# A change to a kernel

A Trainium2 kernel in raw Bass. Each change is traced through the code before it is run; then its result is given, and at the end why.

## The inputs

From the reference program:

~~~python
D_MODEL = 1024
BATCH = 1
SEQ = 256
DEPTH = 1
RMS_EPS = 1e-6
NEG_INF = -1e30
POOL_WIDTH = D_MODEL // 2
POOL_WINDOWS = (2, 4, 8, 16)
POOL_GROUPS = len(POOL_WINDOWS)
POOL_GW = POOL_WIDTH // POOL_GROUPS
RWKV_HEAD_DIM = 64
RWKV_WIDTH = D_MODEL // 2
RWKV_HEADS = RWKV_WIDTH // RWKV_HEAD_DIM
DECAY_LORA = 32
AAA_LORA = 32
GATE_LORA = 96
RWKV_GN_EPS = 64e-5
NSA_HEAD_DIM = 64
NSA_WIDTH = D_MODEL
NSA_HEADS = NSA_WIDTH // NSA_HEAD_DIM
NSA_KV_HEADS = 4
NSA_GROUP = NSA_HEADS // NSA_KV_HEADS
NSA_KV_WIDTH = NSA_KV_HEADS * NSA_HEAD_DIM
N_NSA_BRANCHES = 3
CMP_BLOCK = 32
CMP_STRIDE = 16
CMP_HIDDEN = 256
SLC_BLOCK = 64
N_SELECT = 8
WINDOW = 512
NSA_Q_BLOCK = 64
FORCE_BONUS = 1e3
N_BUCKETS = 32
MAX_EXACT = 16
MAX_DISTANCE = 128
N_BRANCHES = 3
POOL_COLS = POOL_WIDTH
RWKV_COLS = 3 * RWKV_WIDTH + DECAY_LORA + AAA_LORA + GATE_LORA
NSA_COLS = NSA_WIDTH + 2 * N_NSA_BRANCHES * NSA_KV_WIDTH + N_NSA_BRANCHES * NSA_HEADS
N_GROUPS = 4
EXPERTS_PER_GROUP = 8
~~~

The reference program's inputs, by name, type and shape:

~~~text
x: float32 [1, 256, 1024]
rel_bias: float32 [32, 16]
norm_mix: float32 [1, 1024]
w_in: float32 [1, 1024, 4816]
pool_w: float32 [1, 4, 128, 128]
pool_scale: float32 [1, 512]
rw_mu: float32 [1, 1696]
rw_w0: float32 [1, 512]
rw_w_up: float32 [1, 32, 512]
rw_a0: float32 [1, 512]
rw_a_up: float32 [1, 32, 512]
rw_g_up: float32 [1, 96, 512]
rw_k_k: float32 [1, 512]
rw_k_a: float32 [1, 512]
rw_r_k: float32 [1, 8, 64]
rw_gn_w: float32 [1, 512]
rw_gn_b: float32 [1, 512]
cmp_pos_k: float32 [1, 32, 64]
cmp_w1_k: float32 [1, 2048, 256]
cmp_w2_k: float32 [1, 256, 64]
cmp_pos_v: float32 [1, 32, 64]
cmp_w1_v: float32 [1, 2048, 256]
cmp_w2_v: float32 [1, 256, 64]
w_branch: float32 [1, 2048, 1024]
w_merge: float32 [1, 1024, 3072]
b_merge: float32 [1, 3072]
w_out: float32 [1, 1024, 1024]
norm_ffn: float32 [1, 1024]
w_router_grp: float32 [1, 1024, 4]
b_router_grp: float32 [1, 4]
w_router_exp: float32 [1, 1024, 32]
b_router_exp: float32 [1, 32]
w_exp_gate: float32 [1, 32, 1024, 256]
w_exp_up: float32 [1, 32, 1024, 256]
w_exp_down: float32 [1, 32, 256, 1024]
norm_final: float32 [1024]
~~~

## The kernel

This version passes the check below. Parts that the changes do not touch are left out, as marked.

~~~python
import math
from contextlib import ExitStack
import numpy as np
import concourse.bass as bass
from concourse import mybir
F32 = mybir.dt.float32
ALU = mybir.AluOpType
ACT = mybir.ActivationFunctionType
AXX = mybir.AxisListType.X
P = 128
D = 1024
S = 256
NT = S // P
KD = D // P
PW = 512
RW = 512
RH = 8
NH, NG = 16, 4
DH = 64
NCMP, CSTRIDE, CBLOCK = 15, 16, 32
NB = 32
E, EPG, NGRP = 32, 8, 4
DE = 256
CH = 64
NCH = S // CH
NEG = -1.0e30
FAR = 3.0e38
DECAY = math.exp(-0.5)
GELU_C = math.sqrt(2.0 / math.pi)
SLOT = 2048
RING = 12
FRING = 4
C_LORA = 0
C_POOL = 1
C_K, C_R, C_V = 3, 5, 7
C_KC, C_VC = 9, 10
C_Q = (11, 12, 17, 18)
C_W1K, C_W1V = 13, 15
C_KS, C_KW, C_VS, C_VW = 19, 20, 21, 22
C_GATE = 23
C_BRANCH = 35
C_OUT = 43
C_ROUTER = 47
NFRONT = 48
GANG = 4
NGANG = E // GANG
CAP = 32
GCH = 12
NCHUNK = NGANG * GCH
HALVES = ((0, 512), (512, 512))
LAST = ((0, 512), (512, 256), (768, 256))
BY_NSA = (5, 8, 9, 10, 12)
BY_RWKV = (6, 13, 14, 15, 16, 22)
BY_BRANCH = (4, 7, 11, 17, 18)
BY_MERGE = (19, 20)
EARLY = BY_NSA + BY_RWKV + BY_BRANCH + BY_MERGE
ORDER = EARLY + tuple(range(FRING)) + (21,)
NSLOT = len(ORDER)
NWORK = 34 * S + 392
LOW = 8 * S + 296
def slot_of(c):
    return ORDER[c % NSLOT]
def uses_of(c):
    return c // NSLOT + 1 + (NFRONT // FRING if slot_of(c) < FRING else 0)
RWKV_STEPS = []
# ... lines 66 to 70 left out
BRANCHES = (2, 0, 1)
UNITS = [(_g, _u) for _g in range(NG) for _u in range(6)]
BEFORE = 4
DURING = BEFORE + NG + len(UNITS)
NGATE = 12
GATE_SLOTS = (3, 3, 3, 3, 3, 4, 4, 2, 2, 1)
NEARLY = len(GATE_SLOTS)
# ... lines 78 to 80 left out
def columns(parts):
    at, out = 0, {}
    for name, n in parts:
        out[name] = (at, at + n)
        at += n
    return out, at
PARAMS, NPARAMS = columns([
# ... lines 88 to 91 left out
CONSTS, NCONSTS = columns([
# ... lines 93 to 95 left out
LEAD_PARAMS = PARAMS["g_mix"][0]
LEAD_CONSTS = CONSTS["ones"][0]
LATE_CONSTS = CONSTS["headsum"][0]
NDEAD = 2 * SLOT
def t5_bucket(dist):
    n = np.maximum(dist, 0)
    nf = np.maximum(n, 1).astype(np.float32)
    large = 16 + (np.log(nf / np.float32(16)) / np.float32(math.log(8)) * np.float32(16)).astype(np.int32)
    return np.where(n < 16, n, np.minimum(large, NB - 1))
def constants():
    c = np.zeros((P, NCONSTS), np.float32)
    def put(name, a):
        lo, hi = CONSTS[name]
        c[:a.shape[0], lo:hi] = a.reshape(a.shape[0], hi - lo)
# ... lines 110 to 113 left out
    before, upto = sc < tc, sc <= tc
# ... lines 115 to 130 left out
def build_layer(nc, x, params, consts, front, experts, g_final, out, bias_rows):
    ctx = ExitStack()
    with ctx:
        def sb(name, shape):
            return ctx.enter_context(nc.sbuf_tensor(name, shape, F32))
        def sem(name):
            return ctx.enter_context(nc.semaphore(name))
        def like(ap, shape):
            return ap.to_broadcast(shape)
        ring = sb("ring", [P, RING * SLOT])
        table = sb("table", [P, LATE_CONSTS + NDEAD + NPARAMS - LEAD_PARAMS])
        con = table[:, 0:NCONSTS]
        par = table[:, LATE_CONSTS + NDEAD - LEAD_PARAMS:]
        dead = table[:, LATE_CONSTS:LATE_CONSTS + NDEAD]
        tok = sb("tok", [P, NT, D])
# ... lines 146 to 163 left out
        def pr(name, rows=P):
            lo, hi = PARAMS[name]
            return par[0:rows, lo:hi]
        def cn(name, rows=P):
            lo, hi = CONSTS[name]
            return con[0:rows, lo:hi]
        ident = cn("ident")
# ... lines 171 to 216 left out
        def room(n):
            nonlocal spot
            spot += n
            return arf[:, spot - n:spot]
# ... lines 221 to 236 left out
        crowd = ctx.enter_context(nc.sbuf_tensor("crowd", [P, 1], mybir.dt.int32))
        halves = small[:, 192:224]
        rtf = work[:, 8 * S + 2 * E:LOW]
        rt_at, _ = columns([("lg", 72), ("gh", 8), ("ge", 8), ("h1", 64), ("h2", 64), ("gm", 2), ("m1", 2), ("m2", 2),
                            ("tmp", 2), ("w1", 2), ("w2", 2)])
        def rt(name):
            lo, hi = rt_at[name]
            return rtf[:, lo:hi] if hi - lo == 2 else rtf[:, lo:hi].rearrange("p (i n) -> p i n", i=2)
# ... lines 245 to 247 left out
        def store(n):
            return ring[:, n * SLOT:(n + 1) * SLOT] if n < RING else xslot[n - RING]
# ... lines 250 to 253 left out
        bank = [ctx.enter_context(nc.psum_tensor(f"bank{b}", [P, 512], F32)) for b in range(8)]
# ... lines 255 to 258 left out
        bank_free = [sem(f"bank_free{b}") for b in range(8)]
        names = [
# ... lines 261 to 275 left out
            "moe_ready", "member_ready", "crowd_ready", "sel_ready", "wsel_ready", "dense_chain", "gath_ready",
            "ghid_ready", "final_ready", "hT2_ready", "gains_ready", "gains_spread", "gfin_ready", "late_loaded1", "late_loaded2", "squared", "last_copied", "last_total", "last_in", "last_root", "front_gained", "front_scaled", "dve_chain"]
        q = {n: sem(n) for n in names}
        def ordinal():
            seen = {}
            def nth(b):
                seen[b] = seen.get(b, -1) + 1
                return seen[b]
            return nth
        plan = {}
        nth = ordinal()
        def hand(name, b):
            assert name not in plan
            plan[name] = (b, nth(b))
# ... lines 290 to 310 left out
        def hand_early(step):
# ... lines 312 to 314 left out
            if kind == "turn":
                hand(f"tok{i}0", 5), hand(f"tok{i}1", 6)
            elif kind == "finish":
                hand(f"gup{i}", 6 if i else 7)
# ... lines 319 to 328 left out
        def hand_late(step):
# ... lines 330 to 332 left out
            if kind == "turn":
                hand(f"tok{i}2", 7), hand(f"atok{i}", 5)
            elif kind == "finish":
                hand(f"yT{i}", 5)
# ... lines 337 to 346 left out
        def hand_after(step):
            if step is None:
                return
            kind, i, which = step
            if kind == "products":
                hand(f"A{i}10", 7), hand(f"A{i}11", 5)
            elif kind == "local":
                hand(f"y{i}0", 6), hand(f"y{i}1", 7)
# ... lines 355 to 361 left out
        def gate_share(s):
            j = 0
            while s >= GATE_SLOTS[j]:
                s -= GATE_SLOTS[j]
                j += 1
            lo, hi = [2 * KD * t // GATE_SLOTS[j] for t in (s, s + 1)]
            return range(2 * KD * j + lo, 2 * KD * j + hi)
        def gates_done(s):
            return [x // (2 * KD) for x in gate_share(s) if x % (2 * KD) == 2 * KD - 1] if s >= 0 else []
        def hand_gates(s):
            for x in gate_share(s):
                if x % (2 * KD) == 0:
                    j = x // (2 * KD)
                    hand(f"mg{j}", 5 if j in (7, 9) else 4)
# ... lines 376 to 403 left out
        hand("places", 5)
        before_loop = [nth(b) for b in range(8)]
        def full(eng, name):
            b, n = plan[name]
            eng.wait_ge(bank_full[b], n + 1)
            return bank[b]
        def chainer(eng, own):
            count = {}
            def chain(ins, name=None, hold=True):
                name = name or own
                count[name] = count.get(name, 0) + 1
                ins.then_inc(q[name], 1)
                if hold:
                    eng.wait_ge(q[name], count[name])
            chain.count = count
            return chain
        block = ctx.enter_context(nc.Block())
        @block.sync
        def _(sp):
            xt = x.rearrange("(i p) d -> p i d", p=P)
            sp.dma_start(tok[:, 0, :], xt[:, 0, :]).then_inc(q["x_loaded0"], 16)
            sp.dma_start(tok[:, 1, :], xt[:, 1, :]).then_inc(q["x_loaded1"], 16)
            sp.dma_start(con[:, 0:LEAD_CONSTS], consts[:, 0:LEAD_CONSTS]).then_inc(q["lead_loaded"], 16)
            sp.dma_start(par[:, LEAD_PARAMS:], params[:, LEAD_PARAMS:]).then_inc(q["lead_loaded"], 16)
            for s in range(FRING):
                if s == FRING // 2:
                    sp.dma_start(con[:, LEAD_CONSTS:], consts[:, LEAD_CONSTS:]).then_inc(q["small_loaded"], 16)
                    sp.dma_start(par[:, 0:LEAD_PARAMS], params[:, 0:LEAD_PARAMS]).then_inc(q["small_loaded"], 16)
                sp.dma_start(ring[:, s * SLOT:(s + 1) * SLOT], front[s]).then_inc(loaded[s], 16)
# ... lines 433 to 462 left out
        def _(pe):
            def begin(name):
                b, n = plan[name]
                if n:
                    pe.wait_ge(bank_free[b], n)
                return bank[b]
            def end(ins, name):
                ins.then_inc(bank_full[plan[name][0]], 1)
            def chunk(n):
                pe.wait_ge(loaded[n % FRING], 16 * (n // FRING + 1))
                return ring[:, (n % FRING) * SLOT:(n % FRING + 1) * SLOT]
            owed = [0]
            def pe_take():
                owed[0] += 1
            def first(ins):
                if owed[0]:
                    ins.then_inc(taken, owed[0])
                    owed[0] = 0
                return ins
            def mm(o, l, r, k, n):
                return first(pe.matmul(o, l, r, start=(k == 0), stop=(k == n - 1)))
            def project(name, n):
                w = chunk(n).rearrange("p (k c) -> p k c", k=KD)
                o = begin(name)
                for m in range(2):
                    for k in range(KD):
                        last = mm(o[:, m * S:(m + 1) * S], w[:, k, m * P:(m + 1) * P], hT[:, k, :], k, KD)
                end(last, name)
                pe_take()
            for n in range(4):
# ... lines 493 to 497 left out
                for k in range(4):
                    kk = (n % 2) * 4 + k
                    last = pe.transpose(o[:, k * P:(k + 1) * P], xn[:, i, kk * P:(kk + 1) * P], ident)
                end(last, f"xT{n}")
            o = begin("lora_in")
# ... lines 503 to 514 left out
            for i in range(NT):
                last = first(pe.transpose(o[:, i * 48:(i + 1) * 48], gates_f[:, i * P:(i + 1) * P], ident[64:112, 64:112]))
            end(last, "gates")
            pe.wait_ge(q["small_loaded"], 32)
# ... lines 519 to 570 left out
            for f in range(2):
                last = first(pe.transpose(o[:, f * P:(f + 1) * P], gx[:, f * P:(f + 1) * P], ident))
            end(last, "hidT")
            project("ks", C_KS)
# ... lines 575 to 591 left out
            def values(name, c, i):
                w = chunk(c).rearrange("p (k c) -> p k c", k=KD)
                o = bank[plan[name][0]] if i else begin(name)
                for k in range(KD):
                    last = mm(o[:, i * 256:(i + 1) * 256], hT[:, k, i * P:(i + 1) * P], w[:, k, :], k, KD)
                if i:
                    end(last, name)
                    pe_take()
            def early(step):
# ... lines 601 to 604 left out
                if kind == "turn":
                    if i == 0:
                        pe.wait_ge(q["rwkv_ready"], 1)
                    for w_, src in enumerate((bf, kf)):
                        turned(f"tok{i}{w_}", [src[:, m, ts] for m in range(4)])
                elif kind == "products":
                    products(i, 0)
# ... lines 612 to 653 left out
            def chunkwise(name, left, right):
                o = begin(name)
                for h in range(RH):
                    for c in range(2):
                        rows = slice(64 * c, 64 * c + 64)
                        last = pe.matmul(o[rows, h * CH:(h + 1) * CH], left[rows, h, :], right[rows, h, :],
                                         start=True, stop=True)
                end(last, name)
            def late(step):
# ... lines 663 to 666 left out
                if kind == "turn":
                    turned(f"tok{i}2", [mix[:, 8 + m, ts] for m in range(4)])
                    turned(f"atok{i}", [ar[:, m, i, 0, :] for m in range(4)])
                elif kind == "seed":
# ... lines 671 to 741 left out
            def turned(name, parts):
                o = begin(name)
                for b, part in enumerate(parts):
                    last = pe.transpose(o[:, b * P:(b + 1) * P], part, ident)
                end(last, name)
            def products(i, pair):
# ... lines 748 to 760 left out
            def scores(g, u):
                i = 0 if u < 2 else 1
                obank = [begin(f"s{g}{u + p}") for p in range(2)]
                for hp in range(2):
                    for p in range(2):
                        rows = slice(64 * p, 64 * p + 64)
                        keys = kT[rows, :, g, 0:P] if u < 2 else kT[rows, (u - 2) // 2, g, :]
                        last = pe.matmul(obank[p][:, hp * S:(hp + 1) * S], qT[rows, 2 * g + hp, i * P:(i + 1) * P], keys,
                                         start=True, stop=True)
                        if hp:
                            end(last, f"s{g}{u + p}")
            def turn(g, u):
                n = g * 6 + u
                pe.wait_ge(q["prob_ready"], n + 1)
                turned(f"pT{g}{u}", [prob[:, n % 2, s * P:(s + 1) * P] for s in (0, 2, 1, 3)])
            def weigh(g, u, o):
                pe.wait_ge(q["probT_ready"], g * 6 + u + 1)
                i = 0 if u < 2 else 1
                for b in range(2):
                    br, kb = (b, 0) if u < 2 else ((u - 2) // 2, b)
                    for p in range(2):
                        last = pe.matmul(o[64 * p:64 * p + 64, :].rearrange("p (h t) -> p h t", h=2)[:, :, i * P:(i + 1) * P],
                                         vtok[:, br, kb, g * DH:(g + 1) * DH], probT[:, p, b * 2 * P:(b + 1) * 2 * P],
                                         start=False, stop=(b == 1 and (u < 2 or u >= 4)), skip_group_check=True)
                return last
            def turn_compressed(g, i):
                nc_ = 7 if i == 0 else NCMP
                o = begin(f"cT{g}{i}")
                for b in range(4):
                    p, hp = b // 2, b % 2
                    last = pe.transpose(o[0:nc_, b * P:(b + 1) * P], cprob[i][:, 4 * g + 2 * hp + p, :], ident)
                end(last, f"cT{g}{i}")
            pe.wait_ge(q["q_ready"], 4)
# ... lines 794 to 817 left out
            def gate_matmuls(share):
                for x in share:
                    j, m, k = x // (2 * KD), x // KD % 2, x % KD
                    w = chunk(C_GATE + j).rearrange("p (k c) -> p k c", k=KD)
                    o = begin(f"mg{j}") if m == k == 0 else bank[plan[f"mg{j}"][0]]
                    last = mm(o[:, m * S:(m + 1) * S], w[:, k, m * P:(m + 1) * P], hT[:, k, :], k, KD)
                    if m == 1 and k == KD - 1:
                        end(last, f"mg{j}")
                        pe_take()
# ... lines 827 to 882 left out
            def output(n, tiles):
                w = chunk(C_OUT + n).rearrange("p (k c) -> p k c", k=KD)
                name = "outlast" if tiles == (1,) else f"out{n}"
                o = begin(name)
                for i in tiles:
                    for k in range(KD):
                        if n == 0 and i == 0 and k % 2 == 0:
                            pe.wait_ge(q["merged_ready"], k // 2 + 1)
                        last = mm(o[:, i * 256:(i + 1) * 256], merged[:, k, i * P:(i + 1) * P], w[:, k, :], k, KD)
                end(last, name)
                if 1 in tiles:
                    pe_take()
            def turn_sum(n):
                pe.wait_ge(q["sum_ready"], n + 1)
                o = begin(f"hT2{n}")
                for b in range(4):
                    i, k = b % 2, 2 * n + b // 2
                    last = first(pe.transpose(o[:, b * P:(b + 1) * P], tok[:, i, k * P:(k + 1) * P], ident))
                end(last, f"hT2{n}")
            def turn_last(i, name):
                pe.wait_ge(q["sum_ready"], 4 + i)
                o = begin(name)
                for b in range(2):
                    last = first(pe.transpose(o[:, b * P:(b + 1) * P], tok[:, i, (6 + b) * P:(7 + b) * P], ident))
                end(last, name)
            def route(n):
                if n == 3:
                    pe.wait_ge(q["hT_odd_ready"], 3)
                pe.wait_ge(q["hT_ready"], 2 + n + 1)
                w = chunk(C_ROUTER)[:, 0:8 * 36].rearrange("p (k c) -> p k c", k=KD)
                o = begin("router") if n == 0 else bank[plan["router"][0]]
                for k in range(2 * n, 2 * n + 2):
                    for i in range(NT):
                        last = pe.matmul(o[:, i * 36:(i + 1) * 36], hT[:, k, i * P:(i + 1) * P], w[:, k, :],
                                         start=(k == i == 0), stop=(k == KD - 1), skip_group_check=True)
                return last
            output(0, (0, 1))
            output(1, (0, 1))
            turn_sum(0)
            output(2, (0, 1))
            turn_sum(1)
            route(0)
            output(3, (0,))
            turn_sum(2)
            route(1)
            output(3, (1,))
            route(2)
            turn_last(0, "hT23")
            turn_last(1, "hTlast")
            end(route(3), "router")
            full(pe, "router")
            pe.sem_inc(taken, owed[0] + 1)
            for b in (2, 3, 6, 7):
                pe.wait_ge(bank_free[b], before_loop[b])
            for i in range(NT):
                for n in range(2):
                    pe.matmul(total[i][n][:, :], ident, tok[:, i, n * 512:(n + 1) * 512], start=True, stop=False,
                              skip_group_check=True).then_inc(q["residual_held"], 1)
            pe.wait_ge(q["member_ready"], 1)
            o = begin("places")
            pe.matmul(o[:, 0:2 * E], cn("earlier"), member, start=True, stop=False, skip_group_check=True)
            pe.matmul(o[:, E:3 * E], cn("ones"), like(member[:, 0:1, :], [P, 2, E]), start=False, stop=False,
                      skip_group_check=True)
            end(pe.matmul(o[:, 2 * E:3 * E], cn("ones"), member[:, 1, :], start=False, stop=True,
                          skip_group_check=True), "places")
            pe.wait_ge(q["crowd_ready"], 1)
            most = pe.value_load(crowd[0:1, 0:1], min_val=0, max_val=S)
            def weights(c):
                pe.wait_ge(loaded[slot_of(c)], 16 * uses_of(c))
                return store(slot_of(c))
            def spread_gains():
                pe.wait_ge(q["gains_ready"], 1)
                for n in range(2):
                    pe.matmul(bank[n][:, :], cn("ones"), gdiag[:, n * 512:(n + 1) * 512], start=True, stop=True)\
                        .then_inc(q["gains_spread"], 1)
            def gathered_experts():
                def gate_up(gang, k):
                    w = weights(gang * GCH + k).rearrange("p (e n) -> p e n", e=GANG)
                    for e in range(GANG):
                        last = pe.matmul(bank[4][CAP * e:CAP * (e + 1), :], gath[:, k, CAP * e:CAP * (e + 1)],
                                         w[:, e, :], start=(k == 0), stop=(k == KD - 1))
                    if k < KD - 1:
                        last.then_inc(taken, 1)
                    return last
                def gather(o, k):
                    for i in range(NT):
                        last = pe.matmul(o, tok[:, i, k * P:(k + 1) * P], sel[:, i, :], start=(i == 0), stop=(i == 1))
                    return last
                def turn_weights(gang):
                    pe.wait_ge(q["wsel_ready"], gang + 1)
                    for i in range(NT):
                        last = pe.transpose(bank[5][:, (2 + i) * P:(3 + i) * P], wsel[:, i, :], ident)
                    last.then_inc(q["wsel_turned"], 1)
                pe.wait_ge(q["xn2_ready"], NT)
                for j in (0, 1, 4, 5):
                    pe.wait_ge(bank_free[j], before_loop[j])
                pe.wait_ge(q["sel_ready"], 1)
                for k in range(KD + 1):
                    if k < KD:
                        gather(bank[k % 2][:, k // 2 * P:(k // 2 + 1) * P], k).then_inc(q["gathered"], 1)
                    if k:
                        pe.wait_ge(q["gath_ready"], k)
                        last = gate_up(0, k - 1)
                for gang in range(NGANG):
                    if gang:
                        pe.wait_ge(q["sel_ready"], gang + 1)
                        for b in range(2):
                            for kk in range(4):
                                last = gather(bank[b][:, kk * P:(kk + 1) * P], 4 * b + kk)
                            last.then_inc(q["gathered"], 1)
                        turn_weights(gang)
                        for k in range(KD):
                            if k % 4 == 0:
                                pe.wait_ge(q["gath_ready"], KD + (gang - 1) * 2 + (k // 4 + 1))
                            last = gate_up(gang, k)
                    last.then_inc(q["gate_up"], 1)
                    if gang == 0:
                        turn_weights(0)
                    if gang == NGANG - 1:
                        spread_gains()
                    pe.wait_ge(q["ghid_ready"], gang + 1)
                    pe.wait_ge(q["wselT_ready"], gang + 1)
                    for f in range(2):
                        last = pe.transpose(bank[5][:, f * P:(f + 1) * P], ghid[:, f * P:(f + 1) * P], ident)
                        if f == 0:
                            last.then_inc(taken, 1)
                    last.then_inc(q["hid_turned"], 1)
                    down = [weights(gang * GCH + 8 + e).rearrange("p (f d) -> p f d", f=2) for e in range(GANG)]
                    pe.wait_ge(q["ghidT_ready"], gang + 1)
                    def down_part(n, o, lo, w, release):
                        for f in range(2):
                            for e in range(GANG):
                                last = pe.matmul(o[CAP * e:CAP * (e + 1), 0:w], ghidT[:, f, CAP * e:CAP * (e + 1)],
                                                 down[e][:, f, lo:lo + w], start=(f == 0), stop=(f == 1))
                                if release and f and e < GANG - 1:
                                    last.then_inc(taken, 1)
                        last.then_inc(q["downed"], 1)
                    def scatter(i, lo, w):
                        return pe.matmul(total[i][lo // 512][:, lo % 512:lo % 512 + w], wselT[:, i, :], ydown[:, lo:lo + w],
                                         start=False, stop=(gang == NGANG - 1), skip_group_check=True)
                    if gang < NGANG - 1:
                        for n, (lo, w) in enumerate(HALVES):
                            down_part(n, bank[n], lo, w, n == 1)
                        for n, (lo, w) in enumerate(HALVES):
                            pe.wait_ge(q["ydown_ready"], gang * 2 + n + 1)
                            for i in range(NT):
                                last = scatter(i, lo, w)
                                if n == i == 0:
                                    last.then_inc(taken, 1)
                    else:
                        pe.wait_ge(q["gfin_ready"], 2)
                        for n, (lo, w) in enumerate(LAST):
                            if n:
                                pe.wait_ge(q[f"late_loaded{n}"], 16 * GANG)
                            down_part(n, bank[(0, 1, 4)[n]], lo, w, False)
                            pe.wait_ge(q["ydown_ready"], gang * 2 + n + 1)
                            if n == 2:
                                pe.wait_ge(q["squared"], 2 * NT)
                            for i in range(NT):
                                scatter(i, lo, w).then_inc(q["scattered"], 1)
            def dense_experts():
                pe.wait_ge(q["xn2_ready"], NT)
                for gang in range(NGANG):
                    held = [weights(gang * GCH + c) for c in range(GCH)]
                    if gang == NGANG - 1:
                        pe.wait_ge(q["late_loaded1"], 16 * GANG)
                        pe.wait_ge(q["late_loaded2"], 16 * GANG)
                    slot = [held[c].rearrange("p (e n) -> p e n", e=GANG) for c in range(8)]
                    for i in range(NT):
                        r = gang * NT + i
                        for half in range(2):
                            pe.wait_ge(bank_free[4 + half], before_loop[4 + half] + 2 * r)
                            for kk in range(4):
                                k = 4 * half + kk
                                last = pe.transpose(bank[4 + half][:, kk * P:(kk + 1) * P], tok[:, i, k * P:(k + 1) * P], ident)
                            last.then_inc(bank_full[4 + half], 1)
                        pe.wait_ge(q["hT2_ready"], 2 * r + 2)
                        for e in range(GANG):
                            b = e % 2
                            pe.wait_ge(bank_free[b], before_loop[b] + 2 * r + e // 2)
                            for k in range(KD):
                                last = pe.matmul(bank[b][:, :], gath[:, k, :], slot[k][:, e, :],
                                                 start=(k == 0), stop=(k == KD - 1))
                            last.then_inc(bank_full[b], 1)
                        for half in range(2):
                            pe.wait_ge(q["ghid_ready"], 4 * r + 2 * half + 2)
                            pe.wait_ge(bank_free[4 + half], before_loop[4 + half] + 2 * r + 1)
                            for e in range(2):
                                for f in range(2):
                                    last = pe.transpose(bank[4 + half][:, (2 * e + f) * P:(2 * e + f + 1) * P],
                                                        hid[:, 2 * half + e, f * P:(f + 1) * P], ident)
                            last.then_inc(bank_full[4 + half], 1)
                        pe.wait_ge(q["ghidT_ready"], 2 * r + 2)
                        for n in range(2):
                            for e in range(GANG):
                                down = held[8 + e].rearrange("p (f d) -> p f d", f=2)
                                for f in range(2):
                                    last = pe.matmul(total[i][n][:, :], hidm[:, e, f, :], down[:, f, n * 512:(n + 1) * 512],
                                                     start=False, stop=(gang == NGANG - 1), skip_group_check=True)
                        last.then_inc(q["downed"], 1)
                    pe.wait_ge(q["downed"], NT * (gang + 1))
# ... lines 1084 to 1096 left out
            def inverse_root(n, lo, hi):
                pool.wait_ge(q["rms_in"], n + 1)
                pool.tensor_tensor(stat[:, 8 + lo:8 + hi], stat[:, lo:hi], cn("neghalf")[:, lo:hi], ALU.pow)\
                    .then_inc(q["root_ready"], 1)
# ... lines 1101 to 1118 left out
        def _(act):
            def copy(o, i_, scale=1.0):
                return act.activation(o, i_, ACT.Copy, scale=scale)
            def flat(o):
                return o[:, :].rearrange("p (a t) -> p a t", a=2)
            count = {}
            def give(ins, name, job):
                count[name] = count.get(name, 0) + 1
                ins.then_inc(q[name], 1)
                act.wait_ge(q[name], count[name])
                act.sem_inc(bank_free[plan[job][0]], 1)
            def to_hT(jobs, gain):
                for n in (1, 3):
                    i, k0 = n // 2, (n % 2) * 4
                    b0 = full(act, f"{jobs}{n}")
                    for k in range(4):
                        ins = copy(hT[:, k0 + k, i * P:(i + 1) * P], b0[:, k * P:(k + 1) * P],
                                   scale=pr(gain)[:, k0 + k:k0 + k + 1])
                    give(ins, "hT_odd_ready", f"{jobs}{n}")
            act.wait_ge(q["x_loaded1"], 16)
            act.activation(t1.rearrange("p c t -> p (c t)"), tok[:, 1, :], ACT.Square, accum_out=stat[:, 17:18])\
                .then_inc(q["x1_squared"], 1)
            act.wait_ge(q["lead_loaded"], 32)
# ... lines 1142 to 1191 left out
            def queries(n):
                b0 = full(act, f"q{n}")
                give(copy(qT[:, 2 * n:2 * n + 2, :], flat(b0), scale=-DH ** -0.5), "q_ready", f"q{n}")
            def keys(b, name):
                b0 = full(act, name)
                for gp in range(2):
                    src = flat(b0[64 * gp:64 * gp + 64, :])
                    copy(kT[0:64, b, gp::2, :], src)
                    ins = copy(kT[64:128, b, gp::2, :], src)
                give(ins, "k_ready", name)
            def values(b, name):
                b0 = full(act, name)
                give(copy(vtok[:, b, :, :], flat(b0)), "v_ready", name)
# ... lines 1205 to 1222 left out
            def early(step):
# ... lines 1224 to 1226 left out
                if kind == "turn":
                    for w_, dst in enumerate((btok, ktok)):
                        b0 = full(act, f"tok{i}{w_}")
                        give(copy(dst, b0[:, :]), "tok_ready", f"tok{i}{w_}")
                elif kind == "level":
                    name = f"W{i}{which}"
# ... lines 1233 to 1237 left out
            def late(step):
# ... lines 1239 to 1241 left out
                if kind == "turn":
                    b0 = full(act, f"tok{i}2")
                    give(copy(vrow, b0[:, :]), "tok_ready", f"tok{i}2")
                    b0 = full(act, f"atok{i}")
                    give(copy(rhs[:, :, 0, :], b0[:, :].rearrange("p (h v) -> p h v", h=RH)), "tok_ready", f"atok{i}")
# ... lines 1247 to 1257 left out
            def exps(g, u):
                n = 6 * g + u
                act.wait_ge(q["exp_in"], n + 1)
                nb, w = (4, P) if u < 2 else (2, S)
                for b in range(nb):
                    pb = prob[:, n % 2, b * w:(b + 1) * w]
                    ins = act.activation(pb, pb, ACT.Exp, scale=-1.0, bias=astat[:, 8 * (n % 2) + b:8 * (n % 2) + b + 1],
                                         accum_out=astat[:, 16 + 8 * (n % 2) + b:17 + 8 * (n % 2) + b])
                ins.then_inc(q["exp_ready"], 1)
            def turned_compressed(g, i):
                nc_ = 7 if i == 0 else NCMP
                b0 = full(act, f"cT{g}{i}")
                give(copy(cprobT[0:nc_, i, :, :], b0[0:nc_, :].rearrange("p (h t) -> p h t", h=4)), "cprobT_ready",
                     f"cT{g}{i}")
            def gate_tanh(gates):
                for j in gates:
                    b0 = full(act, f"mg{j}")
                    for m in range(2):
                        c = 8 + 8 * (j % 3) + 2 * (j // 3) + m
                        ins = act.activation(gsig[j][:, m, :], b0[:, m * S:(m + 1) * S], ACT.Tanh,
                                             bias=halves[:, c:c + 1], scale=0.5)
                    give(ins, "gsig_ready", f"mg{j}")
# ... lines 1280 to 1310 left out
            act.wait_ge(q["nsa_ready"], NG)
            act.dma_start(tok[:, :, :], x.rearrange("(i p) d -> p i d", p=P)).then_inc(q["x_again"], 16)
            def early_loads(slots):
                for s in slots:
                    c = ORDER.index(s)
                    act.dma_start(store(s), experts[c // GCH, c % GCH]).then_inc(loaded[s], 16)
# ... lines 1317 to 1328 left out
            for i in range(NT):
                act.wait_ge(q["root_ready"], 2 * NT + 1)
                act.wait_ge(q["residual_held"], 2 * (i + 1))
                copy(tok[:, i, :], tok[:, i, :], scale=stat[:, 8 + i:9 + i]).then_inc(q["xn2_ready"], 1)
            act.wait_ge(q["router_in"], 1)
            act.activation(rt("ge"), rt("ge"), ACT.Exp).then_inc(q["router_exp"], 1)
            act.wait_ge(q["router_in"], 2)
            act.activation(rt("w2"), rt("w2"), ACT.Exp).then_inc(q["router_exp"], 1)
            act.wait_ge(q["crowd_ready"], 1)
            most = act.value_load(crowd[0:1, 0:1], min_val=0, max_val=S)
            def spread_gains():
                for n in range(2):
                    act.wait_ge(q["gains_spread"], n + 1)
                    copy(gfin[:, n * 512:(n + 1) * 512], bank[n][:, :]).then_inc(q["gfin_ready"], 1)
            def finish():
                act.wait_ge(q["front_gained"], NT)
                act.wait_ge(q["last_root"], 1)
                for i in range(NT):
                    copy(res[:, i, 0:512], res[:, i, 0:512], scale=stat[:, 8 + i:9 + i]).then_inc(q["front_scaled"], 1)
            def sum_squares(n, i):
                lo, w = LAST[n]
                act.wait_ge(q["scattered"], NT * n + i + 1)
                act.activation(squared[:, i, lo:lo + w], total[i][lo // 512][:, lo % 512:lo % 512 + w],
                               ACT.Square, accum_out=stat[:, 24 + 4 * i + n:25 + 4 * i + n]).then_inc(q["squared"], 1)
            def front_squares():
                sum_squares(0, 0)
                act.wait_ge(q["front_gained"], 1)
                sum_squares(0, 1)
            def gathered_experts():
                for k in range(KD):
                    act.wait_ge(q["gathered"], k + 1)
                    copy(gath[:, k, :], bank[k % 2][:, k // 2 * P:(k // 2 + 1) * P], scale=pr("g_ffn")[:, k:k + 1])\
                        .then_inc(q["gath_ready"], 1)
                for gang in range(NGANG):
                    if gang:
                        act.wait_ge(q["wsel_turned"], gang + 1)
                        copy(wselT, bank[5][:, 2 * P:4 * P].rearrange("p (i t) -> p i t", i=2)).then_inc(q["wselT_ready"], 1)
                    act.wait_ge(q["gate_up"], gang + 1)
                    act.activation(gtanh, bank[4][:, 0:DE], ACT.Tanh, scale=0.5).then_inc(q["gtanh_ready"], 1)
                    if gang == 0:
                        act.wait_ge(q["wsel_turned"], 1)
                        copy(wselT, bank[5][:, 2 * P:4 * P].rearrange("p (i t) -> p i t", i=2)).then_inc(q["wselT_ready"], 1)
                    if gang == NGANG - 1:
                        spread_gains()
                    act.wait_ge(q["hid_turned"], gang + 1)
                    copy(ghidT, bank[5][:, 0:2 * P].rearrange("p (f s) -> p f s", f=2)).then_inc(q["ghidT_ready"], 1)
                    def downed(n, o, lo, w):
                        act.wait_ge(q["downed"], gang * 2 + n + 1)
                        copy(ydown[:, lo:lo + w], o[:, 0:w]).then_inc(q["ydown_ready"], 1)
                    if gang < NGANG - 1:
                        for n, (lo, w) in enumerate(HALVES):
                            downed(n, bank[n], lo, w)
                    else:
                        downed(0, bank[0], *LAST[0])
                        front_squares()
                        downed(1, bank[1], *LAST[1])
                        sum_squares(1, 0)
                        sum_squares(1, 1)
                        downed(2, bank[4], *LAST[2])
                        sum_squares(2, 0)
                        finish()
            def dense_experts():
                act.wait_ge(q["wsel_ready"], 1)
                for gang in range(NGANG):
                    for i in range(NT):
                        r = gang * NT + i
                        for e in range(GANG):
                            b = e % 2
                            act.wait_ge(bank_full[b], before_loop[b] + 2 * r + e // 2 + 1)
                            act.activation(hid[:, e, :], bank[b][:, 0:DE], ACT.Tanh, scale=0.5).then_inc(q["gtanh_ready"], 1)
                        for half in range(2):
                            act.wait_ge(bank_full[4 + half], before_loop[4 + half] + 2 * r + 2)
                            copy(hidm[:, 2 * half:2 * half + 2, :, :],
                                 bank[4 + half][:, :].rearrange("p (e f t) -> p e f t", e=2, f=2))\
                                .then_inc(q["ghidT_ready"], 1)
                spread_gains()
                front_squares()
                sum_squares(1, 0)
                sum_squares(1, 1)
                sum_squares(2, 0)
                finish()
            with act.If(most <= CAP):
                gathered_experts()
            with act.Else():
                dense_experts()
        @block.vector
        def _(dve):
            chain = chainer(dve, "dve_chain")
            def flat(o):
                return o[:, :].rearrange("p (a t) -> p a t", a=2)
            def tt(o, a, b, op):
                return dve.tensor_tensor(o, a, b, op)
            def ts(o, a, s1, s2, op0, op1=None):
                return dve.tensor_scalar(o, a, s1, s2, op0, op1) if op1 is not None else \
                    dve.tensor_scalar(o, a, s1, None, op0)
            def stt(o, a, s1, b, op0, op1):
                return dve.scalar_tensor_tensor(out=o, in0=a, scalar=s1, in1=b, op0=op0, op1=op1)
            roots = [0]
            def squares(row, total, at=0, hold=True):
                o = scratch[:, at:at + row.shape[-1]]
                chain(dve.tensor_tensor_reduce(o, row, row, 1.0, 0.0, ALU.mult, ALU.add, total), hold=hold)
            def mean_in(i):
                roots[0] += 1
                chain(ts(stat[:, i:i + 1], stat[:, 16 + i:17 + i], 1.0 / D, 1e-6, ALU.mult, ALU.add), "rms_in")
            def normalise(i):
                dve.wait_ge(q["root_ready"], i + 1)
                for n in range(2):
                    part = slice(512 * n, 512 * (n + 1))
                    chain(ts(xn[:, i, part], tok[:, i, part], stat[:, 8 + i:9 + i], None, ALU.mult), "xn_ready", hold=False)
            def to_hT(jobs, gain):
                for n in (0, 2):
                    i, k0 = n // 2, (n % 2) * 4
                    b0 = full(dve, f"{jobs}{n}")
                    chain(tt(hT[:, k0:k0 + 4, i * P:(i + 1) * P], b0[:, :].rearrange("p (k t) -> p k t", k=4),
                             like(pr(gain)[:, k0:k0 + 4, None], [P, 4, P]), ALU.mult), "hT_ready")
                    dve.sem_inc(bank_free[plan[f"{jobs}{n}"][0]], 1)
            dve.wait_ge(q["x_loaded0"], 16)
            squares(tok[:, 0, :], stat[:, 16:17])
            mean_in(0)
            normalise(0)
# ... lines 1449 to 1456 left out
            def shift(rows, c, j, tiles):
                r_ = raw[rows, c % 2, j, :]
                chain(tt(mix[rows, tiles, :], r_[:, :, 0:S], r_[:, :, 1:S + 1], ALU.subtract))
                for k in range(tiles.stop - tiles.start):
                    t = tiles.start + k
                    chain(stt(mix[rows, t, :], mix[rows, t, :], pr("mu")[rows, t:t + 1], r_[:, k, 1:S + 1],
                              ALU.mult, ALU.add))
# ... lines 1464 to 1532 left out
            def tiles(t):
                return t.rearrange("p m (i t) -> p m i t", i=2)
# ... lines 1535 to 1566 left out
            def attended(g):
                b0 = full(dve, f"o{g}")
                chain(dve.tensor_copy(yT[:, 8 + 2 * g:10 + 2 * g, :], flat(b0)), "nsa_ready")
                dve.sem_inc(bank_free[plan[f"o{g}"][0]], 1)
# ... lines 1571 to 1723 left out
            def group_scale(i):
                yh = ynorm.rearrange("p (h v) -> p h v", h=RH)
                dve.wait_ge(q["root_ready"], roots[0])
                chain(tt(yh, yh, like(stat[:, 8:16][:, :, None], [P, RH, DH]), ALU.mult), "ynorm_ready")
# ... lines 1728 to 1762 left out
            def sum_turned(n):
                b0 = full(dve, f"hT2{n}")
                chain(tt(hT[:, 2 * n:2 * n + 2, :], flat(b0), like(pr("g_ffn")[:, 2 * n:2 * n + 2, None], [P, 2, S]),
                         ALU.mult), "hT_ready")
                dve.sem_inc(bank_free[plan[f"hT2{n}"][0]], 1)
            for n in range(3):
                b0 = full(dve, f"out{n}")
                o = tok[:, :, n * 256:(n + 1) * 256]
                chain(stt(o, flat(b0), 0.5, o, ALU.mult, ALU.add), "sum_ready")
                dve.sem_inc(bank_free[plan[f"out{n}"][0]], 1)
# ... lines 1773 to 1778 left out
            for i, name in enumerate(("out3", "outlast")):
                b0 = full(dve, name)
                o = tok[:, i, 768:D]
                chain(stt(o, b0[:, i * 256:(i + 1) * 256], 0.5, o, ALU.mult, ALU.add), "sum_ready")
                dve.sem_inc(bank_free[plan[name][0]], 1)
# ... lines 1784 to 1800 left out
            def first_best(values, width, best, hot, tmp):
                shape = [P, 2, width]
                f = like(fall[:, None, 0:width], shape)
                chain(dve.tensor_reduce(best, values, AXX, ALU.max))
                chain(tt(hot, values, like(best[:, :, None], shape), ALU.is_equal))
                chain(tt(hot, hot, f, ALU.mult))
                chain(dve.tensor_reduce(tmp, hot, AXX, ALU.max))
                chain(tt(hot, f, like(tmp[:, :, None], shape), ALU.is_equal))
# ... lines 1809 to 1830 left out
            def seat(gang):
                slots = like(cn("falling")[:, None, 0:CAP], [P, GANG, CAP])
                for i in range(NT):
                    o = sel[:, i, :].rearrange("p (e s) -> p e s", e=GANG)
                    tt(o, slots, like(place[:, i, gang * GANG:(gang + 1) * GANG][:, :, None], [P, GANG, CAP]),
                       ALU.is_equal).then_inc(q["moe_ready"], 1)
            def weigh_seats(gang):
                for i in range(NT):
                    o = sel[:, i, :].rearrange("p (e s) -> p e s", e=GANG)
                    w = wsel[:, i, :].rearrange("p (e s) -> p e s", e=GANG)
                    ins = tt(w, o, like(combine[:, i, gang * GANG:(gang + 1) * GANG][:, :, None], [P, GANG, CAP]), ALU.mult)
                    if i == 1:
                        ins.then_inc(q["wsel_ready"], 1)
# ... lines 1844 to 1854 left out
            def diagonal_gains():
                dve.wait_ge(q["gfin_loaded"], 16)
                tt(gdiag.rearrange("p (c k) -> p c k", k=KD), like(ident[:, :, None], [P, P, KD]), like(gchan[:, None, :], [P, P, KD]), ALU.mult)\
                    .then_inc(q["gains_ready"], 1)
            def front_gain():
                dve.wait_ge(q["gfin_ready"], 2)
                dve.wait_ge(q["scattered"], NT)
                for i in (1, 0):
                    if i == 0:
                        dve.wait_ge(q["squared"], 1)
                    tt(res[:, i, 0:512], total[i][0][:, :], gfin[:, 0:512], ALU.mult).then_inc(q["front_gained"], 1)
            def finish():
                lo, w = LAST[-1]
# ... lines 1868 to 1883 left out
            def gathered_experts():
                for gang in range(NGANG):
                    for b in range(2 if gang else 0):
                        dve.wait_ge(q["gathered"], KD + (gang - 1) * 2 + b + 1)
                        tt(gath[:, 4 * b:4 * b + 4, :], bank[b][:, :].rearrange("p (k s) -> p k s", k=4),
                           like(pr("g_ffn")[:, 4 * b:4 * b + 4, None], [P, 4, P]), ALU.mult).then_inc(q["gath_ready"], 1)
                    if gang == NGANG - 1:
                        diagonal_gains()
                    dve.wait_ge(q["gtanh_ready"], gang + 1)
                    stt(ghid, gtanh, 1.0, bank[4][:, 0:DE], ALU.add, ALU.mult).then_inc(q["moe_ready"], 1)
                    dve.wait_ge(q["moe_ready"], gang * 3 + 3)
                    tt(ghid, ghid, bank[4][:, DE:2 * DE], ALU.mult).then_inc(q["ghid_ready"], 1)
                    dve.wait_ge(q["wsel_turned"], gang + 1)
                    seat(gang + 1)
                    dve.wait_ge(q["moe_ready"], gang * 3 + 5)
                    dve.sem_inc(q["sel_ready"], 1)
                    weigh_seats(gang + 1)
                front_gain()
                finish()
            def dense_experts():
                loop_chain = q["dense_chain"]
                dve.wait_ge(q["wsel_ready"], 1)
                for gang in range(NGANG):
                    step = 0
                    for i in range(NT):
                        r = gang * NT + i
                        for half in range(2):
                            dve.wait_ge(bank_full[4 + half], before_loop[4 + half] + 2 * r + 1)
                            tt(gath[:, 4 * half:4 * half + 4, :], bank[4 + half][:, :].rearrange("p (k t) -> p k t", k=4),
                               like(pr("g_ffn")[:, 4 * half:4 * half + 4, None], [P, 4, P]), ALU.mult).then_inc(q["hT2_ready"], 1)
# ... lines 1914 to 1939 left out
def kernel(**inputs):
# ... lines 1941 to 1943 left out
    def channels(v):
        return v.reshape(-1, P).T
    par = np.zeros((P, NPARAMS), np.float32)
    def put(name, v):
        lo, hi = PARAMS[name]
        par[:v.shape[0], lo:hi] = v
# ... lines 1950 to 1968 left out
    def chunk(n, w):
        c = w.shape[1]
        front[n].reshape(P, KD, -1)[:, :, :c] = w.reshape(KD, P, c).transpose(1, 0, 2)
# ... lines 1972 to 1992 left out
    front[C_ROUTER][:, 0:KD * 36] = wr.reshape(KD, P, 36).transpose(1, 0, 2).reshape(P, -1)
    ex = np.empty((NGANG, GCH, P, SLOT), np.float32)
    gu = ex[:, 0:8].reshape(NGANG, 8, P, GANG, 2, DE)
    for j, key in enumerate(("w_exp_gate", "w_exp_up")):
        gu[:, :, :, :, j] = a[key][0].reshape(NGANG, GANG, KD, P, DE).transpose(0, 2, 3, 1, 4)
    ex[:, 8:12] = a["w_exp_down"][0].reshape(NGANG, GANG, 2, P, D).transpose(0, 1, 3, 2, 4).reshape(NGANG, GANG, P, -1)
    arrays = {
        "x": a["x"][0], "params": par, "consts": constants(), "front": front, "experts": ex,
# ... lines 2001 to 2003 left out
    args = [nc.dram_tensor(n, v.shape, F32, kind="ExternalInput").ap() for n, v in arrays.items()]
    out = nc.dram_tensor("out", (S, D), F32, kind="ExternalOutput").ap()
    rows = nc.dram_tensor("bias_rows", (NH, 384), F32, kind="Internal").ap()
# ... lines 2007 to 2010 left out
~~~

## The check

Each version is built for the chip and then run in the instruction-level simulator with its race detector on. The run must end, and the outputs must be finite and agree with the reference within bounds. A version can fail by a data race, a semaphore race, a deadlock, NaN or inf, wrong values, a read of memory that it has not written, or a refusal by the build. The simulator fills memory that was never written with NaN and refuses most reads of bytes that still belong to an earlier tile. The race detector takes semaphore waits and drains, with what follows from them, as order. Queue order serves between TensorE's matmuls and transposes, except in the row-tile case below; on another engine it does not order a compute instruction's write after an earlier compute instruction's read, whatever the distance. It also counts as data races, when nothing orders them, two engines on one PSUM bank and 32-partition quadrant, reads included; two matmuls from different row tiles of one tiling mode into one bank and quadrant; and two Pool instructions in which different Q7 cores both read or both write the same 16 partitions, the cores being counted from each operand's start partition. A wait on an engine's compute instruction covers its earlier compute instructions. Most reads of SBUF or PSUM bytes last written under another tensor's name are refused, padding included.

## Change 1, to the kernel above

~~~diff
--- before.py
+++ after.py
@@ -932,12 +932,18 @@
             end(route(3), "router")
             full(pe, "router")
             pe.sem_inc(taken, owed[0] + 1)
+            def keep_busy(o, n):
+                for _ in range(n):
+                    pe.matmul(o[:, 0:LATE_CONSTS], ident, con[:, 0:LATE_CONSTS], start=True, stop=True)
             for b in (2, 3, 6, 7):
                 pe.wait_ge(bank_free[b], before_loop[b])
             for i in range(NT):
                 for n in range(2):
                     pe.matmul(total[i][n][:, :], ident, tok[:, i, n * 512:(n + 1) * 512], start=True, stop=False,
                               skip_group_check=True).then_inc(q["residual_held"], 1)
+            for b in (0, 1):
+                pe.wait_ge(bank_free[b], before_loop[b])
+            keep_busy(bank[0], 2)
             pe.wait_ge(q["member_ready"], 1)
             o = begin("places")
             pe.matmul(o[:, 0:2 * E], cn("earlier"), member, start=True, stop=False, skip_group_check=True)
@@ -945,6 +951,7 @@
                       skip_group_check=True)
             end(pe.matmul(o[:, 2 * E:3 * E], cn("ones"), member[:, 1, :], start=False, stop=True,
                           skip_group_check=True), "places")
+            keep_busy(bank[0], 5)
             pe.wait_ge(q["crowd_ready"], 1)
             most = pe.value_load(crowd[0:1, 0:1], min_val=0, max_val=S)
             def weights(c):
@@ -974,7 +981,7 @@
                         last = pe.transpose(bank[5][:, (2 + i) * P:(3 + i) * P], wsel[:, i, :], ident)
                     last.then_inc(q["wsel_turned"], 1)
                 pe.wait_ge(q["xn2_ready"], NT)
-                for j in (0, 1, 4, 5):
+                for j in (4, 5):
                     pe.wait_ge(bank_free[j], before_loop[j])
                 pe.wait_ge(q["sel_ready"], 1)
                 for k in range(KD + 1):
@@ -1007,6 +1014,8 @@
                         if f == 0:
                             last.then_inc(taken, 1)
                     last.then_inc(q["hid_turned"], 1)
+                    if gang == NGANG - 1:
+                        keep_busy(bank[4], 5)
                     down = [weights(gang * GCH + 8 + e).rearrange("p (f d) -> p f d", f=2) for e in range(GANG)]
                     pe.wait_ge(q["ghidT_ready"], gang + 1)
                     def down_part(n, o, lo, w, release):
@@ -1032,6 +1041,8 @@
                     else:
                         pe.wait_ge(q["gfin_ready"], 2)
                         for n, (lo, w) in enumerate(LAST):
+                            if n == 2:
+                                keep_busy(bank[0], 1)
                             if n:
                                 pe.wait_ge(q[f"late_loaded{n}"], 16 * GANG)
                             down_part(n, bank[(0, 1, 4)[n]], lo, w, False)
@@ -1350,10 +1361,6 @@
                 act.wait_ge(q["scattered"], NT * n + i + 1)
                 act.activation(squared[:, i, lo:lo + w], total[i][lo // 512][:, lo % 512:lo % 512 + w],
                                ACT.Square, accum_out=stat[:, 24 + 4 * i + n:25 + 4 * i + n]).then_inc(q["squared"], 1)
-            def front_squares():
-                sum_squares(0, 0)
-                act.wait_ge(q["front_gained"], 1)
-                sum_squares(0, 1)
             def gathered_experts():
                 for k in range(KD):
                     act.wait_ge(q["gathered"], k + 1)
@@ -1380,8 +1387,10 @@
                             downed(n, bank[n], lo, w)
                     else:
                         downed(0, bank[0], *LAST[0])
-                        front_squares()
+                        sum_squares(0, 0)
                         downed(1, bank[1], *LAST[1])
+                        act.wait_ge(q["front_gained"], 1)
+                        sum_squares(0, 1)
                         sum_squares(1, 0)
                         sum_squares(1, 1)
                         downed(2, bank[4], *LAST[2])
@@ -1402,7 +1411,9 @@
                                  bank[4 + half][:, :].rearrange("p (e f t) -> p e f t", e=2, f=2))\
                                 .then_inc(q["ghidT_ready"], 1)
                 spread_gains()
-                front_squares()
+                sum_squares(0, 0)
+                act.wait_ge(q["front_gained"], 1)
+                sum_squares(0, 1)
                 sum_squares(1, 0)
                 sum_squares(1, 1)
                 sum_squares(2, 0)
~~~

### Trace

1. The hunks in order.
 - PE: defines `keep_busy(o, n)`, which issues `n` matmuls of `ident` with `con[:, 0:LATE_CONSTS]` into columns `0:LATE_CONSTS` of a bank, with no increment.
 - PE: after the residual matmuls, waits on `bank_free[0]` and `bank_free[1]`, then two fillers into bank 0.
 - PE: five fillers into bank 0 after "places".
 - PE, gathered path: drops the waits on banks 0 and 1, keeps 4 and 5.
 - PE, last gang: five fillers into bank 4 after `hid_turned`.
 - PE, last gang: one filler into bank 0 before part n=2.
 - ACT: `front_squares` is deleted and its lines written in place. In the gathered path `downed(1, ...)` now comes before the wait on `front_gained` and `sum_squares(0, 1)`. The dense path keeps its order.

2. Operands of the filler. The stationary is `ident`, [128, 128] SBUF; the moving is `con[:, 0:LATE_CONSTS]`, 128 partitions of SBUF F32; the output is PSUM F32. These are the memories the PE reads and writes. The Trainium skill limits one matmul to a bank, 512 fp32 columns. Is `LATE_CONSTS` at most 512? It is `CONSTS["headsum"][0]`, and the list is left out. Names used late in the kernel are `ident`, `ones`, `earlier` (128 columns each) and the narrow `neghalf` and `falling`. Three times 128 is 384, leaving 128 columns for the narrow ones and anything unseen. The printed lines do not fix the total; nothing printed puts it over 512.

3. Are the moving bytes written? `con[:, 0:LEAD_CONSTS]` and `con[:, LEAD_CONSTS:]` are loaded by two DMAs over all 128 partitions, from an array that `np.zeros((P, NCONSTS))` fills. The second group is awaited by `pe.wait_ge(q["small_loaded"], 32)`. The first holds `ident`, with which the PE has already made transposes; its own wait lies in a left-out line or comes through ACT's and DVE's use of the parameters. The bytes are under the one tensor `table`.
 Could they be overwritten later? `dead = table[:, LATE_CONSTS:LATE_CONSTS + NDEAD]` starts exactly where the filler's read stops. `ones` and `ident` are still used in the last gang. No printed line writes below `LATE_CONSTS`.

4. The moved waits: can they deadlock? Program order is: four residual matmuls, each incrementing `residual_held`; waits on `bank_free[0]` and `[1]` at `before_loop`; two fillers; `member_ready`; "places". `before_loop` counts all handed jobs of a bank. The last handed job is `hand("places", 5)`, in bank 5, so the counts for 0 and 1 contain only jobs that the PE has already ended.
 Would their readers wait on something the PE does later? ACT's scaling of `tok` needs `residual_held` 2 and 4, incremented before the new waits. The DVE consumers `sum_turned` and the out sums free their banks right after their reads. The router reading is in left-out lines, but it comes before `member`, which "places" consumes; it cannot need "places". No cycle shows.

5. Bank 0 in the first filler. The wait on `bank_free[0]` is at the full earlier count, so the last reader has finished. `total` must be in banks 2, 3, 6 and 7, the ones awaited before the residuals. So `start=True` on bank 0 clears bits of bank 0 only, and the open accumulations in `total` keep theirs.

6. The five fillers after "places". DVE now reads bank 5 while PE writes bank 0; different banks do not collide. Next writer of bank 0 in the gathered path is `gather(bank[k % 2]...)`: k=0 writes bank 0 columns 0 to 127 with `start=(i == 0)`, and only then is `gathered` incremented. Its order after the fillers is TensorE order; the filler is a full 128-row matmul, so no row tiles differ. Bank 1 needs no new wait, as the PE passed `bank_free[1]` before the branch, and the branch comes later in the same stream.
 Dense path: its first use of bank 0 waits `before_loop[0] + 0`, already met, and writes with `start=(k == 0)`. No later loop count changes, since fillers increment nothing.

7. Middle gang, say 3: `gang == NGANG - 1` is false for 3 and the n==2 filler is in the `else`; nothing is added there.

8. Last gang, 7: fillers into bank 4. Readers of bank 4 are ACT's `gtanh` activation, DVE's `stt(ghid, gtanh, 1.0, bank[4][:, 0:DE], ...)` and DVE's `tt(ghid, ghid, bank[4][:, DE:2 * DE], ...)`. Does the PE know they are over? It passed `pe.wait_ge(q["ghid_ready"], gang + 1)`, 8, before the transposes; the last `tt` makes the eighth increment. That `tt` follows `gtanh_ready` 8, so ACT's read is covered too. The next writer of bank 4 is `down_part(2, bank[4], ...)`, in PE order and with `start=(f == 0)`. ACT reads it only after `downed` 17.
 ACT at that time copies bank 5 into `ghidT`; the filler touches bank 4 only.

9. Bank 0 filler at n=2. Bank 0 earlier held the spread gains, read by ACT and covered by `pe.wait_ge(q["gfin_ready"], 2)`. Then part n=0: ACT copies it and raises `ydown_ready` to 15. PE waited for 15 at n=0 and 16 at n=1. So the read of bank 0 is over. Nothing printed reads bank 0 afterwards; part 2 uses bank 4, and the sums read `total`.

10. `taken` releases ring slots. Does a filler shift it? The printed releases are attached to named instructions or issued by `pe.sem_inc(taken, owed[0] + 1)` before the fillers; `keep_busy` calls `pe.matmul` directly and not through `first`. The totals are the same, and fillers read no ring slot.

11. ACT's new order, last gang, run by hand.
 - PE: part 0, `downed` 15; waits `ydown_ready` 15; scatters, `scattered` 1, 2; part 1 after `late_loaded1`, `downed` 16; waits 16.
 - ACT: copies at 15, `ydown_ready` 15; `sum_squares(0, 0)` at `scattered` 1, `squared` 1; copies at `downed` 16, `ydown_ready` 16; waits `front_gained` 1; `sum_squares(0, 1)`, `squared` 2.
 - DVE: at `scattered` 2 multiplies `total[1][0]`, `front_gained` 1; at `squared` 1 multiplies `total[0][0]`.
 - PE: scatters n=1, `scattered` 3, 4; filler; part 2, `downed` 17; waits `ydown_ready` 17.
 - ACT: `sum_squares(1, 0)` at 3, `(1, 1)` at 4, `squared` 4; copies bank 4 at 17.
 - PE: `squared` at least 4 holds, scatters n=2.
 Every wait has an increment not behind it. Moving the copy earlier only removes a dependency on DVE from it.

12. Collisions in `total`. Bank of `total[1][0]`: DVE reads first, ACT after `front_gained` 1. Bank of `total[0][0]`: ACT first, DVE after `squared` 1. Meaning of `squared` counts is unchanged, because the four sums are still in the order (0,0), (0,1), (1,0), (1,1). PE's second-half scatter at n=2 shares a bank with ACT's reads of columns 512 to 767; `squared` 4 still separates them. The scatters of n=1 write `total[i][1]`, a different bank from what `sum_squares(0, 1)` reads.

13. `ydown[:, 512:768]` is now written perhaps while PE scatters n=0, which reads `ydown[:, 0:512]`: disjoint columns. Gang 6's reads of those columns precede the matmul that raised `downed` 16, so they are covered.

14. Deleted `front_squares`: its two printed callers are both replaced. In the dense path the inlined lines are the former body. DVE's `finish` is left out; the semaphores it can see keep their counts and order.

15. Weighing. The riskiest new access is the bank 4 filler against DVE's last read, closed by `pe.wait_ge(q["ghid_ready"], gang + 1)`; next is the bank 0 filler at n=2, closed by the wait on `ydown_ready` 15. The remaining doubt is the unseen width `LATE_CONSTS` against 512, and a bank release in an unseen line. The forecast is a pass.

Verdict before the run: it passes the check (chance of passing: 90 in 100).

### Result

The version passed the check.

## Why change 1 passed

A near version failed with a data race:

~~~text
RaceCondition: Single-core race (core 0)
WRITE(tok) without proper synchronization with prior op READ(tok) which is PE instruction #1983, but this WRITE is only synchronized with PE instructions through #1979.
Prior Instruction I-2868 :  PE Matmult out=[dt.float32@bank0_set:[[512, 128], [1, 512]]] in=[dt.float32@tok_set:[[2048, 128], [1, 512]], dt.float32@table_set:[[4642, 128], [1, 128]]] start_tensor_calc=True stop_tensor_calc=True tile_size=(128, 128) tile_position=(0, 0) 
[cut]
~~~

From that version to this one:

~~~diff
--- before.py
+++ after.py
@@ -935,5 +935,5 @@
             def keep_busy(o, n):
                 for _ in range(n):
-                    pe.matmul(o[:, :], ident, tok[:, 0, 0:512], start=True, stop=True)
+                    pe.matmul(o[:, 0:LATE_CONSTS], ident, con[:, 0:LATE_CONSTS], start=True, stop=True)
             for b in (2, 3, 6, 7):
                 pe.wait_ge(bank_free[b], before_loop[b])
@@ -1015,4 +1015,6 @@
                             last.then_inc(taken, 1)
                     last.then_inc(q["hid_turned"], 1)
+                    if gang == NGANG - 1:
+                        keep_busy(bank[4], 5)
                     down = [weights(gang * GCH + 8 + e).rearrange("p (f d) -> p f d", f=2) for e in range(GANG)]
                     pe.wait_ge(q["ghidT_ready"], gang + 1)
@@ -1038,5 +1040,4 @@
                                     last.then_inc(taken, 1)
                     else:
-                        keep_busy(bank[4], 4)
                         pe.wait_ge(q["gfin_ready"], 2)
                         for n, (lo, w) in enumerate(LAST):
~~~

The place most likely to break is the moving operand of `keep_busy`. The near version read `tok[:, 0, 0:512]`, and its run stopped at a write of `tok` not ordered after PE instruction #1983, a matmul into bank 0 that reads `tok` and `table`; the write was synchronized with the PE only through #1979.

The message does not name the writer. It is likely ACT's `copy(tok[:, i, :], tok[:, i, :], ...)` at i=0, which waits for `residual_held` at `2 * (i + 1)`, that is 2. That covers the residual matmuls up to the second. The fillers come after all four and increment nothing, so this wait does not reach them.

This version reads `con[:, 0:LATE_CONSTS]`. The printed writers of those columns are the two constant loads, and `dead` begins exactly at `LATE_CONSTS`. The residual matmuls also read `tok`, but each carries `.then_inc(q["residual_held"], 1)`.

The deciding rule comes from the check and its message: a write after another engine's read needs a wait that covers the read. The Trainium skill's overview likewise says that engines run in parallel and synchronize only through semaphores.

The fillers' outputs are held by the moved waits on banks 0 and 1, by `pe.wait_ge(q["ghid_ready"], gang + 1)` for bank 4, and by the `ydown_ready` wait before n=2.

On a chip. No chip run of this version is shown, and a pass in the simulator leaves that open.

The trace in hindsight. The forecast was right. Step 3 decided it: it asked who could overwrite the moving bytes and closed that with `dead` starting at `LATE_CONSTS`, the point on which the near version failed. One statement in step 13 was false, without effect: ACT's copy into `ydown[:, 512:768]` cannot run while the PE scatters n=0, because it waits for `downed` 16, which a matmul after those scatters raises. 

Steps 2 and 5 rested on left-out lines: the width `LATE_CONSTS`, and `total` lying in banks 2, 3, 6 and 7. Step 3's wait of the PE for the first load and step 4's reading of the router bank also rested on them. The pass settles these for the build and the simulator. The message gives a `table` row of 4642 elements; less `NDEAD` = 4096, that leaves 546 for `LATE_CONSTS` and the parameters from `LEAD_PARAMS` on together, so 512 was not proved by the print.

To carry over. When filler matmuls without increments are added, check not only the bank they write but also who next writes the SBUF operand they read, and whether that writer's wait covers matmuls issued after the counted ones.
